# A change to a kernel

A Trainium2 kernel in raw Bass. Each change is traced through the code before it is run; then its result is given, and at the end why.

## The inputs

From the reference program:

~~~python
D_MODEL = 1024
BATCH = 1
SEQ = 256
DEPTH = 2
HEAD_DIM = 64
N_HEAD_SLOTS = D_MODEL // HEAD_DIM
MIX_WIDTH = N_HEAD_SLOTS * HEAD_DIM
HEADS_PER_MIXER = N_HEAD_SLOTS // 2
KV_HEADS = 2
GROUP = HEADS_PER_MIXER // KV_HEADS
HQ = HEADS_PER_MIXER * HEAD_DIM
KVW = KV_HEADS * HEAD_DIM
Q_BLOCK = 128
NSA_CMP_LEN = 32
NSA_CMP_STRIDE = 16
NSA_SEL_LEN = 64
NSA_SEL_TOP = 8
NSA_WINDOW = 512
NSA_FORCE = 1e4
SWA_WINDOW = 128
MOBA_BLOCK = 256
MOBA_TOP = 3
MOBA_Q_CHUNK = 32
REL_BUCKETS = 32
REL_MAX_DIST = 128
D_FF = ((8 * D_MODEL // 3 + 255) // 256) * 256
RMS_EPS = 1e-6
NEG = -1e30
AB_WIDTH = HQ + 6 * KVW + 3 * HEADS_PER_MIXER + HQ + 2 * KVW
CD_WIDTH = HQ + 2 * KVW + 3 * HQ
N_EVEN = (DEPTH + 1) // 2
N_ODD = DEPTH // 2
DEPTH_2 = 1
MIX_WIDTH_2 = D_MODEL
ATTN_WIDTH = MIX_WIDTH_2 // 2
N_Q_HEADS = ATTN_WIDTH // HEAD_DIM
N_KV_HEADS = 2
KV_WIDTH = N_KV_HEADS * HEAD_DIM
TOK_WIDTH = MIX_WIDTH_2 - ATTN_WIDTH
N_TOK_HEADS = TOK_WIDTH // HEAD_DIM
CHUNK = 128
def setup_inputs(seed=0):
    out = dict(first_inputs(seed))
    for name, value in second_inputs(seed + 1).items():
        if name != "x":
            out[name + "_2"] = value
    return out
def setup_inputs(seed=0):
    import zlib
    import numpy as np
    out = dict(_drawn_inputs(seed))
    spreads = {}
    factors = {'swa_sinks': 8.0,
     'b_ada_2': 5.744,
     'g_norm1_2': 5.083,
     'g_q_2': 8.0,
     'g_k_2': 8.0,
     'g_tok_v_2': 8.0,
     'b_s_2': 8.0,
     'g_attn_out_2': 7.397,
     'g_tok_out_2': 7.247,
     'g_norm2_2': 5.274,
     'b_conv_2': 8.0}
    for name, (base, spread) in spreads.items():
        noise = np.random.default_rng([zlib.crc32(name.encode()), seed]).standard_normal(out[name].shape)
        drawn = base * np.exp(spread * noise) if base else spread * noise
        out[name] = __import__('jax').numpy.asarray(drawn.astype(out[name].dtype))
    for name, factor in factors.items():
        out[name] = (out[name] * factor).astype(out[name].dtype)
    return out
~~~

## The kernel

This version passes the check below. Parts that the changes do not touch are left out, as marked.

~~~python
import math
from contextlib import ExitStack
import numpy as np
import concourse.bass as bass
from concourse import mybir
F32 = mybir.dt.float32
F32R = mybir.dt.float32r
ALU = mybir.AluOpType
ACT = mybir.ActivationFunctionType
AX = mybir.AxisListType.X
P = 128
D = 1024
KT = D // P
S = 256
QT = S // P
HD = 64
H = 8
G = 2
FF = 2816
FT = FF // P
REL = 32
NCMP, CLEN, CSTR = 15, 32, 16
EPS = 1e-6
BIG = 1e30
UW = 1024
COPIES = 16
RING = 6
MW = 3 * D
HW = S + 2
# ... lines 30 to 33 left out
for _name, _n in (("ab", AB_UNITS), ("f0", FFN_UNITS), ("cd", CD_UNITS), ("f1", FFN_UNITS),
                  ("sb", SB_UNITS), ("f2", FFN_UNITS)):
# ... lines 36 to 38 left out
CONST = {}
_c = 0
for _name, _n in (("ident", P), ("ones", P), ("cmpmask", QT * 16), ("rowvalid", QT), ("select", P), ("headmask", H),
                  ("blockones", P), ("rot", P), ("tri", P), ("neg1", P), ("cos", S), ("sin", S),
                  ("stickmask", 3 * P)):
# ... lines 44 to 62 stand in the diff
                      ("f0", ((2, SCALE), (2, SHIFT), (1, GATE), (3, SCALE), (3, SHIFT))),
# ... lines 64 to 69 left out
    JOBS_END[_name] = len(JOBS)
# ... lines 71 to 76 left out
def shape_constants():
    c = np.zeros((P, CONST_COLS), np.float32)
    def put(name, a):
        at, n = CONST[name]
# ... lines 81 to 122 left out
    rel = np.zeros((REL + 2, 768), np.float32)
    rel[rel_bucket(far), np.arange(512)] = -1.0
# ... lines 125 to 129 left out
        self.sem, self.n, self.i, self.per = sem, 0, None, 0
# ... lines 131 to 142 left out
def build_program(nc, A):
    with ExitStack() as ctx:
        def sb(name, shape, dt=F32):
            return ctx.enter_context(nc.sbuf_tensor(name, shape, dt))
        def sem(name):
            return ctx.enter_context(nc.semaphore(name))
        x = sb("x", [P, KT, S])
        hH = sb("hH", [P, KT, HW], F32R)
        hL = sb("hL", [P, KT, HW], F32R)
        raw = sb("raw", [P, RING, UW])
        wH = sb("wH", [P, RING, UW], F32R)
        wL = sb("wL", [P, RING, UW], F32R)
        modbuf = sb("modbuf", [P, 4, D])
        crow = sb("crow", [P, 2, D])
# ... lines 157 to 159 left out
        vt = sb("vt", [P, QT, 5, P])
        strips = sb("strips", [P, 8, S, 2])
        wst = strips[:, 0:2, :, :].rearrange("p a s j -> p (a s j)").rearrange("p (h c) -> p h c", h=H)
        bc = sb("bc", [P, QT, 16, H])
        otok = sb("otok", [P, QT, D])
        tt = otok[:, :, :].rearrange("p q (k s) -> p (q k) s", s=S)
        cw = otok[:, :, :].rearrange("p q n -> p (q n)").rearrange("p (l e) -> p l e", e=HD)
        sn = sb("sn", [P, 2, 512])
        pr = sb("pr", [P, 2, 512])
        pt = sb("pt", [P, 2, 512])
        sq = sb("sq", [P, 2, 512])
        lnms = sb("lnms", [P, S])
        rstd = sb("rstd", [P, S])
        aH = sb("aH", [P, 4, S], F32R)
        aL = sb("aL", [P, 4, S], F32R)
        gwH = sb("gwH", [P, KT, 24], F32R)
        gwL = sb("gwL", [P, KT, 24], F32R)
        con = sb("con", [P, CONST_COLS])
        par = sb("par", [P, PARAM_COLS])
        mv = sb("mv", [P, 6, KT])
        sc1 = sb("sc1", [P, 6, KT])
# ... lines 181 to 197 left out
        bank = [ctx.enter_context(nc.psum_tensor(f"bank{i}", [P, 512], F32)) for i in range(8)]
# ... lines 199 to 201 left out
        def param(name, rows=P):
            at, n = PARAM[name]
            return par[0:rows, at:at + n]
        def strip(n, cols=slice(0, S)):
            return strips[:, n // 2, cols, n % 2]
        ident, ones = const("ident"), const("ones")
        normw = param("normw").rearrange("p (n k) -> p n k", k=KT)
        modb = param("modb").rearrange("p (m j) -> p m j", j=24)
# ... lines 210 to 213 left out
        rel = strips[0:REL + 2, 0:2, :, :].rearrange("p a s j -> p (a s j)")[:, 0:768]
        hot_cmp = proj[:, 9:13, :].rearrange("p a s -> p (a s)")
        par_landed = sem("par_landed")
        con_landed = sem("con_landed")
        x_landed = [sem(f"x_landed{i}") for i in range(2)]
        rel_landed = sem("rel_landed")
        hot_landed = sem("hot_landed")
        raw_full = [sem(f"raw_full{i}") for i in range(RING)]
        hi_ready = [sem(f"hi_ready{i}") for i in range(3)]
        lo_ready = [sem(f"lo_ready{i}") for i in range(3)]
        unit_used = [sem(f"unit_used{i}") for i in range(3)]
# ... lines 225 to 227 left out
        mod_used = sem("mod_used")
        c_landed = sem("c_landed")
        shift_psum = sem("shift_psum")
        kc_zero = sem("kc_zero")
        cw_landed = sem("cw_landed")
        table_half = sem("table_half")
# ... lines 234 to 236 left out
        misc_psum = sem("misc_psum")
        misc_taken = sem("misc_taken")
        sq_ready = sem("sq_ready")
        pair_ready = sem("pair_ready")
        sq_used = sem("sq_used")
        rstd_ready = sem("rstd_ready")
# ... lines 243 to 249 stand in the diff
        unit_scaled = sem("unit_scaled")
        proj_done = sem("proj_done")
        v_psum = sem("v_psum")
# ... lines 253 to 266 left out
        gw_ready = sem("gw_ready")
# ... lines 268 to 303 left out
        act_done = sem("act_done")
# ... lines 305 to 322 left out
        mixf_ready = sem("mixf_ready")
# ... lines 324 to 332 stand in the diff
        SCALED0 = {"cd": 0, "sb": 18}
# ... lines 334 to 380 left out
        gates_f = sq[0:24, 1, S:2 * S]
# ... lines 382 to 394 left out
        def proj_bank(phase, e):
            if phase == "ab":
                return bank[3] if e == 2 else bank[4 + AB_NUMBER[e] % 2]
            if e in (2, 3):
                return bank[e - 2]
            last = NPROJ[phase] - e
            return bank[4 + e % 2] if last > 2 or phase == "sb" else bank[4 - last]
# ... lines 402 to 414 left out
        def jobs_of(phase, t):
            if phase == "f2":
                return 0
# ... lines 418 to 428 stand in the diff
                return 16 * ((d - JOBS_END["start"]) // 2 + 1)
            return 16 * ((d - JOBS_END["ab"]) // 4 + 1)
        def job_buffer(d):
# ... lines 432 to 434 left out
            if d < JOBS_END["ab"]:
                n = (d - JOBS_END["start"]) % 2
                return modbuf[:, n, :], mod_full[n], job_value(d)
            n = (d - JOBS_END["ab"]) % 4
# ... lines 439 to 444 stand in the diff
        Y_UNIT = {"cd": BASE["cd"] + 18, "sb": BASE["sb"] + 14}
        FIDX = {"ab": 0, "f0": 1, "f1": 2, "f2": 3}
        def wait_y(eng, phase, b):
# ... lines 448 to 451 left out
            else:
                wait_unit(eng, 23 if phase == "ab" else BASE[phase] + 3 * FT - 1)
# ... lines 454 to 460 stand in the diff
        @block.sync
        def _(sp):
# ... lines 463 to 484 stand in the diff
                while Cursor.job < n:
# ... lines 486 to 522 stand in the diff
            for n in range(2):
                for g in range(G):
                    sp.dma_start(cw_values[n][g * HD:(g + 1) * HD],
                                 A["cmp_w"][1][:, n * CLEN // 2:(n + 1) * CLEN // 2]).then_inc(cw_landed, 16)
# ... lines 527 to 554 left out
            for e in range(2, SB_UNITS):
                load_unit(BASE["sb"] + e + RING)
                jobs_upto(JOBS_END["f1"] + min(KT, 2 * e // 3))
                if e == 2:
                    sp.dma_start(wst, A["w_s"]).then_inc(wst_landed, 16)
            ffn("f2")
            for b in range(4):
                sp.wait_ge(out_ready, b + 1)
                sp.dma_start(A["out"][:, 2 * b:2 * b + 2, :], tt[:, 2 * b:2 * b + 2, :]).then_inc(out_stored, 16)
# ... lines 564 to 573 stand in the diff
                pool.dma_start(strips[a:P:8].rearrange("p a s j -> p a (s j)"), diag).then_inc(strips_landed, 16)
        @block.scalar
        def _(act):
            chain = Count(act_done)
            def link(ins):
# ... lines 579 to 595 stand in the diff
                while hi.at < min(n, N_UNITS):
                    split_high(hi.at)
                    hi.at += 1
            def norm_rstd(n):
                act.wait_ge(sq_used, 4 * n + 4)
                link(nc.scalar.activation(lnms[:, :], bank[6][:, 0:S], ACT.Ln, bias=epst[:, 0:1], scale=1.0 / D))
                nc.scalar.activation(rstd[:, :], lnms[:, :], ACT.Exp, scale=-0.5).then_inc(rstd_ready, 1)
            def squares(n, ready, src):
                if n > 0:
# ... lines 605 to 626 stand in the diff
                                     ACT.Copy).then_inc(sh_ready, 1)
            def raw_high(a, k):
                act.wait_ge(x_ready, KT * (a - 1) + k + 1)
                nc.scalar.activation(hH[:, k, 0:S], x[:, k, :], ACT.Copy, scale=sc1[:, a, k:k + 1]).then_inc(hH_ready, 1)
# ... lines 631 to 650 left out
            def unit_column(phase, e, scale=1.0):
                wait_unit(act, BASE[phase] + e)
                nc.scalar.activation(ucol[:, e % 2:e % 2 + 1], proj_bank(phase, e)[:, S:S + 1], ACT.Copy,
                                     scale=scale).then_inc(ucol_ready, 1)
# ... lines 655 to 675 left out
            def ffn(phase, norm, a):
# ... lines 677 to 732 left out
                if phase == "f0":
                    act.wait_ge(c_landed, 32)
                    nc.scalar.activation(crow[:, 1, :], crow[:, 1, :], ACT.Silu).then_inc(csil_ready, 1)
# ... lines 736 to 738 left out
            nc.scalar.preload_act_table_set("natural_log_exp_and_others")
# ... lines 740 to 761 stand in the diff
                if b >= 4:
                    act.wait_ge(pt_psum, b - 3)
                for q, (lo, up) in enumerate(((0, P), (P, 3 * P))):
                    last = nc.scalar.activation(dst[:, lo:up], src[:, lo:up], ACT.Exp, bias=nm[:, b, q:q + 1],
                                                scale=-1.0, accum_out=sm[:, b, q:q + 1])
                last.then_inc(prob_ready, 1)
                if b >= 16:
                    h = ab_head(b)
                    nc.scalar.activation(sinkx[:, h, :], nm[:, b, :], ACT.Exp,
                                         bias=param("sinks")[:, h:h + 1]).then_inc(sink_exp, 1)
# ... lines 772 to 781 left out
            def ab_features_high(f):
# ... lines 783 to 786 left out
                dst = aH[:, f, :] if f < 4 else hH[:, f - 4, 0:S]
                nc.scalar.activation(dst, ab_o_bank(f)[:, 0:S], ACT.Copy).then_inc(fT_high, 1)
# ... lines 789 to 799 stand in the diff
                else:
# ... lines 801 to 808 stand in the diff
            ab_take(7)
# ... lines 810 to 983 left out
        def _(dve):
            chain = Count(dve_done)
            def link(ins):
# ... lines 987 to 1000 stand in the diff
                while lo.at < min(n, N_UNITS):
                    split_low(lo.at)
                    lo.at += 1
# ... lines 1004 to 1020 left out
            def jobs_upto(n):
                while lo.job < n:
                    do_job(lo.job)
                    lo.job += 1
            def take(name):
                dve.wait_ge(misc_psum, misc[name] + 1)
            def taken(ins):
                ins.then_inc(misc_taken, 1)
# ... lines 1029 to 1036 left out
            def norm_a(a):
# ... lines 1038 to 1040 left out
                for k in range(KT):
                    ins = V.scalar_tensor_tensor(out=tt[:, k, :], in0=x[:, k, :], scalar=scale[:, k:k + 1],
# ... lines 1043 to 1045 left out
            def add_pair(n, b):
                buf = squares_buffer(n, b)
                dve.wait_ge(sq_ready, 4 * n + b + 1)
                V.tensor_tensor(buf[:, 0:S], buf[:, 0:S], buf[:, S:2 * S], ALU.add).then_inc(pair_ready, 1)
# ... lines 1050 to 1137 left out
            def ffn(phase, m):
# ... lines 1139 to 1143 left out
                def step(t):
# ... lines 1145 to 1159 left out
                    else:
# ... lines 1161 to 1173 left out
                        for n in range(2):
                            z = sq[:, t % 2, n * S:(n + 1) * S]
                            dst = pr[:, t % 2, n * S:(n + 1) * S]
                            ins = V.scalar_tensor_tensor(out=dst[:, 0:S - 1], in0=z[:, 1:S],
# ... lines 1178 to 1203 left out
            dve.wait_ge(par_landed, 16)
            link(V.tensor_scalar(nsink[:, :], param("sinks"), -1.0, None, ALU.mult))
# ... lines 1206 to 1208 left out
            V.scalar_tensor_tensor(out=sc1[:, 4:6, :], in0=modb[:, 4:6, KT:2 * KT], scalar=1.0, in1=normw[:, 8:10, :],
                                   op0=ALU.add, op1=ALU.mult)
# ... lines 1211 to 1268 stand in the diff
                win = bass.AP(base_ap.tensor, base_ap.offset, [list(base_ap.ap[0]), [1, CLEN], [CSTR, NCMP]])
                V.tensor_tensor(pt[:, n, :].rearrange("p (l n) -> p l n", n=16)[:, :, 0:NCMP], win,
                                bcast(param("pe").unsqueeze(2), [P, CLEN, NCMP]), ALU.add).then_inc(kpe_ready, 1)
# ... lines 1272 to 1282 left out
            def ab_weigh(s):
                t, sums = ab_heads(s)[0], sm[:, 2 * s:2 * s + 2, :]
                if s < 8:
                    dve.wait_ge(prob_ready, 2 * s + 2)
                    link(V.reciprocal(sums, sums))
                    gates = gt[:, :, :].rearrange("p q (g t j) -> p t j g q", g=G, j=3)[:, t, 1 + s % 2]
                    ins = V.tensor_tensor(sums, sums, gates, ALU.mult)
# ... lines 1290 to 1313 left out
            for s in range(AB_STEPS):
# ... lines 1315 to 1340 left out
                if s == 3:
                    take("cscore")
                    for q in range(QT):
# ... lines 1344 to 1346 left out
                        ins = V.tensor_tensor(dst, src, bias, ALU.add)
# ... lines 1348 to 1383 left out
            for e in range(18):
# ... lines 1385 to 1391 stand in the diff
                take_unit("cd", e, CD_SCALE[e])
# ... lines 1393 to 1493 left out
            link(V.tensor_scalar(qgain[:, 0:1], param("gqk")[:, 0:1], 0.125, None, ALU.mult))
# ... lines 1495 to 1500 left out
                        link(V.tensor_scalar(out, src, param("gqk")[:, 1:2], None, ALU.mult))
# ... lines 1502 to 1548 left out
            for q in range(QT):
                ins = V.tensor_tensor(otok[:, q, 0:512].rearrange("p (h d) -> p h d", d=HD),
# ... lines 1551 to 1582 left out
        @block.tensor
# ... lines 1584 to 1591 stand in the diff
                return mm(out, lhs_l, rhs_h, start=False, stop=stop, skip_group_check=True)
            def misc_free(name):
                if misc[name] > 0:
                    pe.wait_ge(misc_taken, misc[name])
            def sum_square(n, b):
                if b == 0 and n >= 1:
                    pe.wait_ge(rstd_ready, n)
# ... lines 1599 to 1608 left out
            def norm_sums(name):
                for b in range(4):
                    sum_square(NORMS.index(name), b)
            def project(phase, e):
# ... lines 1613 to 1616 left out
                slot = p % RING
# ... lines 1618 to 1710 left out
            def keep_clock(bk, n):
                for _ in range(n):
                    mm(bk[:, 384:512], ident, ones, start=True, stop=True, skip_group_check=True)
            def ffn(phase, a):
# ... lines 1715 to 1732 left out
                def down(t, i=None):
# ... lines 1734 to 1736 left out
                    slot = p % RING
# ... lines 1738 to 1759 left out
            def scores(a, h, qtile, ktile):
                r = slice((h // 4) * HD, (h // 4 + 1) * HD)
                q, k = proj[r, qtile + h % 4, :], proj[r, ktile, :]
                bk = bank[4 + slot_of(a)]
# ... lines 1764 to 1820 stand in the diff
                misc_free(name)
                win = pt[:, n, :].rearrange("p (l n) -> p l n", n=16)
# ... lines 1823 to 1834 left out
            def ab_project(e):
                n = AB_NUMBER[e]
                if n >= 2:
                    pe.wait_ge(proj_done, n - 1)
                unit_ready(e)
                slot = e % RING
# ... lines 1841 to 1870 stand in the diff
                if s == 0:
# ... lines 1872 to 1892 left out
            def ab_pv(s):
                t, _, _, vcol = ab_heads(s)
# ... lines 1895 to 1902 left out
                cols = [slice(i * HD, (i + 1) * HD) for i in range(2)]
# ... lines 1904 to 1915 left out
            def ab_out(e):
# ... lines 1917 to 1923 left out
                slot = e % RING
                for m in range(KT):
                    last = three(bank[2 + m // 2][:, (m % 2) * S:(m % 2 + 1) * S], wH[:, slot, m * P:(m + 1) * P],
                                 wL[:, slot, m * P:(m + 1) * P], high, low, kt == 0 and m % 2 == 0, kt == 7)
# ... lines 1928 to 1953 stand in the diff
                if s == 3:
                    misc_free("cscore")
# ... lines 1956 to 2000 left out
            def stick_z(h):
# ... lines 2002 to 2005 left out
                    pe.wait_ge(zabs_ready, h)
# ... lines 2007 to 2013 stand in the diff
                    pe.wait_ge(proj_done, PROJ0["cd"] + 15)
# ... lines 2015 to 2225 left out
    wga = w[:, cuts["ga"]:cuts["ga"] + 24]
# ... lines 2227 to 2258 left out
        put("modb", tiles(a["mod_b"][m // 2, m % 2]), at=24 * m)
    put("modb", tiles(a["b_ada_2"][0]), at=96)
    put("normw", tiles(a["norm_w"].reshape(-1)))
    put("normw", tiles(a["g_norm1_2"][0]), at=64)
    put("normw", tiles(a["g_norm2_2"][0]), at=72)
    put("normw", tiles(a["g_final_2"]), at=80)
    put("gout", tiles(a["g_attn_out_2"][0]))
    put("gout", tiles(a["g_tok_out_2"][0]), at=4)
    put("gqk", np.tile(a["g_q_2"][0], 2)[:, None])
    put("gqk", np.tile(a["g_k_2"][0], 2)[:, None], at=1)
    put("gtokv", np.tile(a["g_tok_v_2"], (P, 1)))
    put("sinks", np.tile(a["swa_sinks"], (P, 1)))
# ... lines 2271 to 2284 left out
        cols = matrices[m][:, j * P:(j + 1) * P]
        mods[n] = cols.reshape(KT, P, P).transpose(1, 0, 2).reshape(P, D) if n in ON_TENSOR else cols.T
    consts, hot_cmp, rel = shape_constants()
# ... lines 2288 to 2305 left out
    aps["table"] = nc.dram_tensor("bias_table", (P, 1024), F32, kind="Internal").ap()
# ... lines 2307 to 2311 left out
~~~

## The check

Each version is built for the chip and then run in the instruction-level simulator with its race detector on. The run must end, and the outputs must be finite and agree with the reference within bounds. A version can fail by a data race, a semaphore race, a deadlock, NaN or inf, wrong values, a read of memory that it has not written, or a refusal by the build. The simulator fills memory that was never written with NaN and refuses most reads of bytes that still belong to an earlier tile.

## Change 1, to the kernel above

~~~diff
--- before.py
+++ after.py
@@ -44,19 +44,20 @@
     CONST[_name] = (_c, _n)
     _c += _n
 CONST_COLS = _c
+CONST_START = CONST["cmpmask"][0]
 CONST_FIRST = CONST["blockones"][0]
 PARAM = {}
 _c = 0
-for _name, _n in (("c", KT), ("modb", 6 * 24), ("normw", 11 * KT), ("relblock", 32),
-                  ("sinks", H), ("wga", KT * 24), ("pe", CLEN), ("gout", 8), ("gqk", 2),
+for _name, _n in (("c", KT), ("modb", 6 * 24), ("normw", 11 * KT), ("sinks", H),
+                  ("relblock", 32), ("wga", KT * 24), ("pe", CLEN), ("gout", 8), ("gqk", 2),
                   ("gtokv", HD), ("conv", FT * 8), ("bs", 4 * P)):
     PARAM[_name] = (_c, _n)
     _c += _n
 PARAM_COLS = _c
-PARAM_FIRST = PARAM["pe"][0]
+PARAM_FIRST = PARAM["relblock"][0]
 SHIFT, SCALE, GATE = range(3)
 MODS = [(0, part * KT + k) for k in range(KT) for part in (SCALE, SHIFT)]
-ON_TENSOR = [2 * k + 1 for k in (1, 3, 5, 6, 7)]
+ON_TENSOR = [2 * KT - 1]
 JOBS = [job for n, job in enumerate(MODS) if n not in ON_TENSOR]
 JOBS_END = {"start": len(JOBS)}
 for _name, _parts in (("ab", ((1, SCALE), (1, SHIFT), (0, GATE))),
@@ -243,7 +244,10 @@
         x_ready = sem("x_ready")
         y_ready = sem("y_ready")
         sh_ready = sem("sh_ready")
-        hf_ready = sem("hf_ready")
+        warm_ready = sem("warm_ready")
+        unit_full = [sem(f"unit_full{i}") for i in range(6)]
+        xr_ready = sem("xr_ready")
+        row_ready = sem("row_ready")
         hH_ready = sem("hH_ready")
         h_ready = sem("h_ready")
         ucol_ready = sem("ucol_ready")
@@ -324,9 +328,9 @@
         mixH_ready = sem("mixH_ready")
         out_ready = sem("out_ready")
         out_stored = sem("out_stored")
-        PAIRED = [1, 3, 5, 7, 10]
+        PAIRED = [0, 1, 3, 5, 7, 10]
         NORMS = ["A0", "B0", "A1", "B1", "A2", "B2", "A3", "B3", "A4", "A5", "A6"]
-        MISC = ["table", "gates", "bc", "gatesT", "cmpk", "cmpv", "vrep", "cscore"]
+        MISC = ["table", "bc", "gates", "gatesT", "cmpk", "cmpv", "vrep", "cscore"]
         misc = {name: i for i, name in enumerate(MISC)}
         PROJ0 = {"ab": 0, "cd": 13, "sb": 31}
         NPROJ = {"ab": 13, "cd": 18, "sb": 14}
@@ -418,11 +422,16 @@
             return 2 if t < 16 else TAIL_JOBS[t]
         strips_flat = strips[:, :, :, :].rearrange("p a s j -> p (a s j)")
         proj_flat = proj[:, :, :].rearrange("p a b -> p (a b)")
-        start_slots = [raw[:, 4, :], raw[:, 5, :], modbuf[:, 0, :], modbuf[:, 1, :], modbuf[:, 2, :], modbuf[:, 3, :],
-                       vt[:, :, :, :].rearrange("p q a b -> p (q a b)")[:, 0:D], proj_flat[:, 0:D], proj_flat[:, D:2 * D],
-                       strips_flat[:, D:2 * D], strips_flat[:, 2 * D:3 * D], strips_flat[:, 3 * D:4 * D],
-                       sn[:, :, :].rearrange("p a b -> p (a b)"), pr[:, :, :].rearrange("p a b -> p (a b)"),
-                       modbuf[:, 0, :], modbuf[:, 2, :]]
+        start_units = [vt[:, :, :, :].rearrange("p q a b -> p (q a b)")[:, 0:D], sn[:, :, :].rearrange("p a b -> p (a b)"),
+                       pr[:, :, :].rearrange("p a b -> p (a b)")]
+        start_values = modbuf[:, 1:4, :]
+        start_units += [start_values[:, c, :] for c in range(3)]
+        start_slots = [raw[:, q, :] for q in range(RING)]
+        start_slots += [modbuf[:, 0, :], proj_flat[:, 0:D], proj_flat[:, D:2 * D], strips_flat[:, D:2 * D],
+                        strips_flat[:, 2 * D:3 * D], raw[:, 2, :], raw[:, 3, :], raw[:, 4, :], raw[:, 5, :],
+                        strips_flat[:, 3 * D:4 * D]]
+        raw_freed = [1, 2, 12, 13, 14, 15]
+        warm = rstd[:, 0:P]
         ON_VECTOR = [n for n in range(2 * KT) if n not in ON_TENSOR]
         def job_value(d):
             if d < JOBS_END["ab"]:
@@ -439,6 +448,8 @@
             return modbuf[:, n, :], job_full[n], job_value(d)
         def cls(p):
             return p % 3, p // 3 + 1
+        def split_count(p):
+            return p // 3 - 1
         def wait_unit(eng, p):
             c, n = cls(p)
             eng.wait_ge(unit_used[c], n)
@@ -454,7 +465,9 @@
         def bcast(ap, shape):
             return ap.broadcast_to(shape)
         def squares_buffer(n, b):
-            return pr[:, b - 2, :] if n > 0 and b >= 2 else sq[:, b % 2, :]
+            if b >= 2:
+                return pr[:, b - 2, :] if n > 0 else pt[:, b - 2, :]
+            return sq[:, b, :]
         def wait_mods(eng, m, *parts):
             eng.wait_ge(mod_used, max(JOBS_DONE[m, part] for part in parts))
         block = ctx.enter_context(nc.Block())
@@ -463,22 +476,28 @@
             def load_unit(p):
                 if p >= N_UNITS:
                     return
-                c, n = cls(p)
+                c = p % 3
                 slot = p % RING
-                if p >= RING:
-                    sp.wait_ge(lo_ready[c], n - 2)
+                if p >= 2 * RING:
+                    sp.wait_ge(lo_ready[c], split_count(p - RING))
+                else:
+                    sp.wait_ge(mod_used, raw_freed[slot])
                 sp.dma_start(raw[:, slot, :], A["weights"][p]).then_inc(raw_full[slot], 16)
             def load_job(d):
                 if d >= JOBS_END["ab"] + 4:
                     sp.wait_ge(mod_used, d - 3)
                 elif d >= JOBS_END["start"] + 2:
                     sp.wait_ge(mod_used, d - 1)
+                else:
+                    sp.wait_ge(unit_used[d - JOBS_END["start"]], 1)
                 dst, landed, _ = job_buffer(d)
                 sp.dma_start(dst, A["mods"][d + len(ON_TENSOR)]).then_inc(landed, 16)
             def load_start_job(q):
-                if q >= 14:
-                    sp.wait_ge(mod_used, ON_VECTOR.index((2, 4)[q - 14]) + 1)
+                if 11 <= q < 15:
+                    sp.wait_ge(mod_used, q - 8)
                 sp.dma_start(start_slots[q], A["mods"][q]).then_inc(start_full[q], 16)
+            def load_start_unit(e):
+                sp.dma_start(start_units[e], A["weights"][e]).then_inc(unit_full[e], 16)
             class Cursor:
                 job = JOBS_END["start"]
             def jobs_upto(n):
@@ -486,37 +505,36 @@
                     load_job(Cursor.job)
                     Cursor.job += 1
             sp.dma_start(par[:, 0:PARAM_FIRST], A["params"][:, 0:PARAM_FIRST]).then_inc(par_landed, 16)
+            sp.dma_start(con[:, 0:CONST_START], A["consts"][:, 0:CONST_START]).then_inc(con_landed, 16)
+            sp.dma_start(rel, A["rel"]).then_inc(rel_landed, 16)
             for half in range(2):
                 ks = slice(half * KT // 2, (half + 1) * KT // 2)
                 sp.dma_start(x[:, ks, :], A["xT"][:, ks, :]).then_inc(x_landed[half], 16)
-                if half == 0:
-                    sp.dma_start(crow[:, 0, :], bass.AP(A["c"].tensor, 0, [[0, P], [1, D]])).then_inc(c_landed, 16)
+            sp.dma_start(crow[:, 0, :], bass.AP(A["c"].tensor, 0, [[0, P], [1, D]])).then_inc(c_landed, 16)
             load_start_job(0)
-            sp.dma_start(con[:, 0:CONST_FIRST], A["consts"][:, 0:CONST_FIRST]).then_inc(con_landed, 16)
+            load_start_unit(0)
             load_start_job(1)
-            load_unit(0)
+            load_start_unit(1)
+            load_start_job(15)
             load_start_job(2)
+            load_start_unit(2)
             load_start_job(3)
-            load_unit(1)
-            load_start_job(4)
-            load_start_job(5)
-            sp.dma_start(rel, A["rel"]).then_inc(rel_landed, 16)
-            load_start_job(6)
-            load_start_job(7)
-            load_unit(2)
-            for q in (8, 9, 10, 11, 12, 13, 15, 14):
+            for e in range(3, 6):
+                load_start_unit(e)
+            for q in range(4, 15):
                 load_start_job(q)
-            load_unit(3)
+            load_unit(6)
             sp.dma_start(hot_cmp, A["hot_cmp"]).then_inc(hot_landed, 16)
-            for p in range(4, RING):
-                load_unit(p)
             sp.dma_start(par[:, PARAM_FIRST:], A["params"][:, PARAM_FIRST:]).then_inc(par_landed, 16)
-            for p in range(6, 8):
-                load_unit(p)
+            sp.dma_start(con[:, CONST_START:CONST_FIRST], A["consts"][:, CONST_START:CONST_FIRST]).then_inc(con_landed, 16)
+            load_unit(7)
+            load_unit(8)
+            load_unit(9)
+            sp.wait_ge(unit_used[2], 2)
             sp.wait_ge(h_ready, KT)
             for g in range(G):
                 sp.dma_start(cw[g * HD:(g + 1) * HD], A["cmp_w"][0]).then_inc(cw_landed, 16)
-            for p in range(8, 12):
+            for p in range(10, 12):
                 load_unit(p)
             jobs_upto(JOBS_END["start"] + 2)
             sp.wait_ge(misc_psum, misc["bc"] + 1)
@@ -564,10 +582,12 @@
             sp.wait_ge(out_stored, 64)
         @block.gpsimd
         def _(pool):
+            nc.gpsimd.memset(warm, 1.0).then_inc(warm_ready, 1)
             nc.gpsimd.memset(kc[:, :, :], 0.0).then_inc(kc_zero, 1)
             nc.gpsimd.memset(epst[:, :], EPS).then_inc(eps_ready, 1)
             pool.wait_ge(table_out, 16)
-            pool.wait_ge(h_ready, KT)
+            pool.wait_ge(mod_used, JOBS_END["start"])
+            pool.wait_ge(shift_psum, 1)
             for a in (0, 4, 1, 5, 2, 6, 3, 7):
                 diag = bass.AP(A["table"].tensor, 2 * (P - 1 - a),
                                [[8 * 1024 - 2 * 8, COPIES], [1024, 8], [1, 2 * S]])
@@ -579,17 +599,17 @@
                 chain.inc(ins)
                 act.wait_ge(chain.sem, chain.now())
             class Cursor:
-                at = 0
+                at = RING
             hi = Cursor()
             def split_high(p, i=None):
                 c, n = cls(p)
                 slot = p % RING
                 if i is None:
-                    act.wait_ge(raw_full[slot], 16 * (p // RING + 1))
-                    if p >= RING:
+                    act.wait_ge(raw_full[slot], 16 * (p // RING))
+                    if p >= 2 * RING:
                         act.wait_ge(unit_used[c], n - 2)
                 else:
-                    act.wait_ge(raw_full[slot], i * 16 + 16 * (p // RING + 1))
+                    act.wait_ge(raw_full[slot], i * 16 + 16 * (p // RING))
                     act.wait_ge(unit_used[c], i * 2 + (n - 2))
                 nc.scalar.activation(wH[:, slot, :], raw[:, slot, :], ACT.Copy).then_inc(hi_ready[c], 1)
             def split_upto(n):
@@ -605,22 +625,26 @@
                     act.wait_ge(sq_used, 4 * n)
                 for b in range(4):
                     ready(b)
-                    if n == 0 and b >= 2:
-                        act.wait_ge(sq_used, b - 1)
                     nc.scalar.activation(squares_buffer(n, b), src(b), ACT.Square).then_inc(sq_ready, 1)
             def norm_a(a):
                 n = NORMS.index(f"A{a}")
                 squares(n, lambda b: act.wait_ge(x_landed[b // 2], 16) if a == 0 else act.wait_ge(x_ready, KT * (a - 1) + 2 * b + 2),
                         lambda b: xfl[:, b * 512:(b + 1) * 512])
                 norm_rstd(n)
-            def first_high(k):
-                act.wait_ge(hf_ready, k + 1)
+            def first_row(k):
+                act.wait_ge(xr_ready, k // 2 + 1)
+                act.wait_ge(mod_used, ON_VECTOR.index(2 * k) + 1)
                 if 2 * k + 1 in ON_TENSOR:
                     act.wait_ge(shift_psum, ON_TENSOR.index(2 * k + 1) + 1)
-                    link(nc.scalar.activation(mv[:, 0, k:k + 1], bank[7][:, k * HD:k * HD + 1], ACT.Identity,
+                    link(nc.scalar.activation(mv[:, 0, k:k + 1], bank[6][:, S:S + 1], ACT.Identity,
                                               bias=modb[:, 0, k:k + 1]))
-                nc.scalar.activation(hH[:, k, 0:S], tt[:, k, :], ACT.Identity,
-                                     bias=mv[:, 0, k:k + 1]).then_inc(hH_ready, 1)
+                else:
+                    act.wait_ge(mod_used, ON_VECTOR.index(2 * k + 1) + 1)
+                nc.scalar.activation(tt[:, k, :], tt[:, k, :], ACT.Identity, bias=mv[:, 0, k:k + 1],
+                                     scale=sc1[:, 0, k:k + 1]).then_inc(row_ready, 1)
+            def first_high(k):
+                act.wait_ge(row_ready, k + 1)
+                nc.scalar.activation(hH[:, k, 0:S], tt[:, k, :], ACT.Copy).then_inc(hH_ready, 1)
             def shift_high(a):
                 wait_mods(act, a, SHIFT)
                 nc.scalar.activation(hH[:, :, S:HW], bcast(mv[:, a, :].unsqueeze(2), [P, KT, 2]),
@@ -740,22 +764,20 @@
             act.wait_ge(par_landed, 16)
             act.wait_ge(eps_ready, 1)
             norm_a(0)
-            first_high(0)
-            split_upto(2)
-            first_high(1)
-            nc.scalar.activation(gwH[:, :, :].rearrange("p k n -> p (k n)"), param("wga"),
-                                 ACT.Copy).then_inc(gw_ready, 1)
-            first_high(2)
-            split_upto(3)
-            first_high(3)
+            first_row(0)
             act.wait_ge(misc_psum, misc["table"] + 1)
             for n in range(2):
-                nc.scalar.activation(pt[:, n, :], bank[n][:, :], ACT.Copy).then_inc(misc_taken if n else table_half, 1)
+                nc.scalar.activation(pt[:, n, :], bank[(2, 7)[n]][:, :],
+                                     ACT.Copy).then_inc(misc_taken if n else table_half, 1)
+            first_high(0)
+            for k in range(1, 7):
+                first_row(k)
+                first_high(k)
             act.wait_ge(table_half, 1)
             act.wait_ge(misc_taken, misc["table"] + 1)
             act.dma_start(A["table"], pt[:, :, :].rearrange("p a b -> p (a b)")).then_inc(table_out, 16)
-            for k in range(4, KT):
-                first_high(k)
+            first_row(7)
+            first_high(7)
             def ab_exp(b):
                 src, dst = ab_neg_tile(b), ab_prob_tile(b)
                 act.wait_ge(neg_ready, b + 1)
@@ -789,11 +811,13 @@
             def ab_take(e):
                 n = AB_NUMBER[e]
                 take_proj("ab", e, proj[:, AB_TILE[n], :], -0.125 if AB_TILE[n] >= 5 else 1.0)
-            split_upto(4)
-            for e in range(3):
+            split_upto(7)
+            for e in range(2):
                 ab_take(e)
-                split_upto(5 + e)
-            split_upto(9)
+            act.wait_ge(par_landed, 32)
+            nc.scalar.activation(gwH[:, :, :].rearrange("p k n -> p (k n)"), param("wga"),
+                                 ACT.Copy).then_inc(gw_ready, 1)
+            ab_take(2)
             for q in range(QT):
                 if q == 0:
                     act.wait_ge(v_psum, 1)
@@ -801,8 +825,9 @@
                     wait_unit(act, 5)
                 nc.scalar.activation(vt[:, q, 0:3, :], bank[q][:, 0:384].rearrange("p (c n) -> p c n", c=3),
                                      ACT.Copy).then_inc(vab_ready, 1)
+            split_upto(10)
+            ab_take(6)
             split_upto(11)
-            ab_take(6)
             act.wait_ge(misc_psum, misc["gatesT"] + 1)
             nc.scalar.activation(small[:, 0:48], bank[7][:, 0:48], ACT.Exp, scale=-1.0).then_inc(misc_taken, 1)
             split_upto(12)
@@ -987,14 +1012,14 @@
                 chain.inc(ins)
                 dve.wait_ge(chain.sem, chain.now())
             class Cursor:
-                at = 0
+                at = RING
                 job = 0
             lo = Cursor()
             V = nc.vector
-            def split_low(p, i=None):
-                c, n = cls(p)
+            def split_low(p):
+                c = p % 3
                 slot = p % RING
-                dve.wait_ge(hi_ready[c], n if i is None else i * 2 + n)
+                dve.wait_ge(hi_ready[c], split_count(p))
                 V.tensor_tensor(wL[:, slot, :], raw[:, slot, :], wH[:, slot, :].bitcast(F32),
                                 ALU.subtract).then_inc(lo_ready[c], 1)
             def split_upto(n):
@@ -1211,58 +1236,45 @@
             V.tensor_tensor(gw1[:, 0:4, :], modb[:, 0:4, 2 * KT:24], nw[:, :, 1], ALU.mult)
             V.tensor_copy(gw1[:, 4:6, :], modb[:, 4:6, 2 * KT:24])
             link(V.tensor_copy(mv[:, :, :], modb[:, :, 0:KT]))
-            def first_rows(k):
-                dve.wait_ge(mod_used, ON_VECTOR.index(2 * k) + 1)
-                V.scalar_tensor_tensor(out=tt[:, k, :], in0=x[:, k, :], scalar=sc1[:, 0, k:k + 1],
-                                       in1=rstd[:, :], op0=ALU.mult, op1=ALU.mult).then_inc(hf_ready, 1)
+            def first_norm(b):
+                V.tensor_tensor(tt[:, 2 * b:2 * b + 2, :], x[:, 2 * b:2 * b + 2, :],
+                                bcast(rstd[:, :].unsqueeze(1), [P, 2, S]), ALU.mult).then_inc(xr_ready, 1)
             def first_low(k):
                 dve.wait_ge(hH_ready, k + 1)
-                V.scalar_tensor_tensor(out=hL[:, k, 0:S], in0=tt[:, k, :], scalar=mv[:, 0, k:k + 1],
-                                       in1=hH[:, k, 0:S].bitcast(F32), op0=ALU.add, op1=ALU.subtract
-                                       ).then_inc(h_ready, 1)
+                V.tensor_tensor(hL[:, k, 0:S], tt[:, k, :], hH[:, k, 0:S].bitcast(F32),
+                                ALU.subtract).then_inc(h_ready, 1)
+            for b in range(4):
+                add_pair(0, b)
+            jobs_upto(1)
+            dve.wait_ge(rstd_ready, 1)
+            first_norm(0)
             jobs_upto(2)
-            dve.wait_ge(rstd_ready, 1)
-            first_rows(0)
-            split_upto(1)
+            first_norm(1)
+            jobs_upto(3)
+            first_norm(2)
+            first_norm(3)
+            jobs_upto(4)
             first_low(0)
-            jobs_upto(3)
-            first_rows(1)
-            split_upto(2)
-            jobs_upto(4)
             first_low(1)
-            jobs_upto(5)
-            first_rows(2)
-            jobs_upto(6)
-            dve.wait_ge(gw_ready, 1)
-            V.tensor_tensor(gwL[:, :, :].rearrange("p k n -> p (k n)"), param("wga"),
-                            gwH[:, :, :].rearrange("p k n -> p (k n)").bitcast(F32), ALU.subtract).then_inc(gw_ready, 1)
-            first_low(2)
-            first_rows(3)
-            split_upto(3)
-            jobs_upto(7)
-            first_low(3)
-            jobs_upto(8)
-            first_rows(4)
-            jobs_upto(9)
-            first_low(4)
-            first_rows(5)
-            jobs_upto(10)
-            first_low(5)
-            first_rows(6)
-            jobs_upto(11)
+            jobs_upto(JOBS_END["start"])
+            for k in range(2, 6):
+                first_low(k)
+            split_upto(7)
             first_low(6)
-            first_rows(7)
             first_low(7)
-            split_upto(4)
-            take("gates")
-            taken(V.tensor_copy(gates_f, bank[7][0:24, 0:S]))
-            split_upto(5)
             take("bc")
+            dve.wait_ge(con_landed, 32)
             link(V.tensor_scalar(bc[:, :, :, :].rearrange("p q n h -> p (q n h)"), bank[2][:, 0:S], -1.0, None,
                                  ALU.mult))
             cmask = bcast(const("cmpmask").rearrange("p (q n) -> p q n", q=QT).unsqueeze(3), [P, QT, 16, H])
             taken(V.tensor_tensor(bc[:, :, :, :], bc[:, :, :, :], cmask, ALU.add))
-            split_upto(6)
+            dve.wait_ge(gw_ready, 1)
+            V.tensor_tensor(gwL[:, :, :].rearrange("p k n -> p (k n)"), param("wga"),
+                            gwH[:, :, :].rearrange("p k n -> p (k n)").bitcast(F32), ALU.subtract).then_inc(gw_ready, 1)
+            split_upto(8)
+            take("gates")
+            taken(V.tensor_copy(gates_f, bank[7][0:24, 0:S]))
+            split_upto(9)
             def compressed_input(e, n):
                 dve.wait_ge(proj_done, e + 1)
                 base_ap = proj[:, e, :]
@@ -1385,7 +1397,7 @@
                 if e == 16:
                     neg_scores(24, MOBA_ORDER[0])
                 if e == 17:
-                    dve.wait_ge(con_landed, 32)
+                    dve.wait_ge(con_landed, 48)
                     stick_in(0)
                     values(VALUES["cd"][16])
                     break
@@ -1584,8 +1596,8 @@
         def _(pe):
             mm = nc.tensor.matmul
             def unit_ready(p, i=None):
-                c, n = cls(p)
-                pe.wait_ge(lo_ready[c], n if i is None else i * 2 + n)
+                n = split_count(p)
+                pe.wait_ge(lo_ready[p % 3], n if i is None else i * 2 + n)
             def three(out, lhs_h, lhs_l, rhs_h, rhs_l, start, stop):
                 mm(out, lhs_h, rhs_h, start=start, stop=False, skip_group_check=True)
                 mm(out, lhs_h, rhs_l, start=False, stop=False, skip_group_check=True)
@@ -1764,57 +1776,67 @@
                 mm(bk[:, 0:P], q[:, 0:P], k[:, 0:P], start=True, stop=True, skip_group_check=True)
                 mm(bk[:, P:3 * P], q[:, P:2 * P], k, start=True, stop=True,
                    skip_group_check=True).then_inc(scores_psum, 1)
-            pe.wait_ge(par_landed, 16)
             def shift_product(q):
-                k = MODS[q][1]
                 pe.wait_ge(start_full[q], 16)
                 for n in range(KT):
-                    last = mm(bank[7][:, k * HD:(k + 1) * HD], start_slots[q][:, n * P:(n + 1) * P],
+                    last = mm(bank[6][:, S:S + HD], start_slots[q][:, n * P:(n + 1) * P],
                               bcast(cvec[:, n:n + 1], [P, HD]), start=(n == 0), stop=(n == KT - 1),
                               skip_group_check=True)
                 last.then_inc(shift_psum, 1)
-            def first_products(e, ks):
-                if ks[0] == 0:
-                    unit_ready(e)
-                for k in ks:
-                    pe.wait_ge(h_ready, k + 1)
-                    cols = slice(k * P, (k + 1) * P)
-                    last = three(proj_bank("ab", e)[:, 0:S], wH[:, e, cols], wL[:, e, cols], hH[:, k, 0:S], hL[:, k, 0:S],
-                                 k == 0, k == KT - 1)
-                if ks[-1] == KT - 1:
+            def first_columns(e, k):
+                if k == 0:
+                    pe.wait_ge(unit_full[e], 16)
+                pe.wait_ge(row_ready, k + 1)
+                last = mm(proj_bank("ab", e)[:, 0:S], start_units[e][:, k * P:(k + 1) * P], tt[:, k, :],
+                          start=(k == 0), stop=(k == KT - 1), skip_group_check=True)
+                if k == KT - 1:
                     last.then_inc(unit_used[e], 1)
+            def first_values(k):
+                if k == 0:
+                    for e in range(3, 6):
+                        pe.wait_ge(unit_full[e], 16)
+                cols = slice(k * P, (k + 1) * P)
+                for q in range(QT):
+                    out = bank[q][:, 0:384].rearrange("p (c n) -> p c n", c=3)
+                    row = tt[:, k, q * P:(q + 1) * P]
+                    if q == 0 or k < KT - 1:
+                        last = mm(out, row, start_values[:, :, cols], start=(k == 0), stop=(k == KT - 1),
+                                  skip_group_check=True)
+                        if k == KT - 1:
+                            last.then_inc(v_psum, 1)
+                    else:
+                        for c in range(3):
+                            mm(out[:, c], row, start_values[:, c, cols], start=False, stop=True,
+                               skip_group_check=True).then_inc(unit_used[c], 1)
+            pe.wait_ge(warm_ready, 1)
+            for _ in range(5):
+                mm(bank[0][:, 384:512], warm, warm, start=True, stop=True, skip_group_check=True)
             pe.wait_ge(con_landed, 16)
-            norm_sums("A0")
-            keep_clock(bank[2], 8)
-            shift_product(3)
-            first_products(0, (0,))
-            first_products(0, (1,))
-            first_products(1, (0, 1))
             pe.wait_ge(rel_landed, 16)
             for half in range(2):
-                out = bank[half][:, :].rearrange("p (n j) -> p n j", j=2)
+                out = bank[(2, 7)[half]][:, :].rearrange("p (n j) -> p n j", j=2)
                 for j in range(2):
                     last = mm(out[:, :, j], rel[:, 512 + j * P:512 + (j + 1) * P], rel[:, half * S:(half + 1) * S], start=True, stop=True,
                               skip_group_check=True)
             last.then_inc(misc_psum, 1)
-            first_products(0, (2,))
-            first_products(1, (2,))
-            shift_product(7)
+            norm_sums("A0")
+            keep_clock(bank[0], 12)
+            pe.wait_ge(par_landed, 16)
             for e in range(2):
-                first_products(e, (3,))
-            first_products(2, (0, 1, 2, 3))
+                first_columns(e, 0)
+            pe.wait_ge(rstd_ready, 1)
+            shift_product(15)
+            first_columns(2, 0)
+            keep_clock(bank[0], 3)
             for e in range(3):
-                first_products(e, (4,))
-            shift_product(11)
-            for e in range(3):
-                first_products(e, (5,))
-            shift_product(13)
-            for e in range(3):
-                first_products(e, (6,))
-            shift_product(15)
-            keep_clock(bank[2], 4)
-            for e in range(3):
-                first_products(e, (7,))
+                first_columns(e, 1)
+            first_values(0)
+            first_values(1)
+            keep_clock(bank[6], 6)
+            for k in range(2, KT):
+                for e in range(3):
+                    first_columns(e, k)
+                first_values(k)
             def compress(name, n):
                 pe.wait_ge(cw_landed, 32 if n == 0 else 96)
                 pe.wait_ge(kpe_ready, n + 1)
@@ -1841,30 +1863,11 @@
                 H3 = wH[:, slot, :].rearrange("p (k n) -> p k n", k=KT)
                 L3 = wL[:, slot, :].rearrange("p (k n) -> p k n", k=KT)
                 for k in range(KT):
+                    if e == RING:
+                        pe.wait_ge(h_ready, k + 1)
                     last = three(proj_bank("ab", e)[:, 0:S], H3[:, k], L3[:, k], hH[:, k, 0:S], hL[:, k, 0:S], k == 0,
                                  k == KT - 1)
                 last.then_inc(unit_used[e % 3], 1)
-            def ab_values():
-                for c in range(3):
-                    unit_ready(3 + c)
-                for q in range(QT):
-                    out = bank[q][:, 0:384].rearrange("p (c n) -> p c n", c=3)
-                    for k in range(KT):
-                        cols = slice(k * P, (k + 1) * P)
-                        h, l = hH[:, k, q * P:(q + 1) * P], hL[:, k, q * P:(q + 1) * P]
-                        mm(out, h, wH[:, 3:6, cols], start=(k == 0), stop=False, skip_group_check=True)
-                        mm(out, l, wH[:, 3:6, cols], start=False, stop=False, skip_group_check=True)
-                        if q == 0 or k < KT - 1:
-                            last = mm(out, h, wL[:, 3:6, cols], start=False, stop=(k == KT - 1), skip_group_check=True)
-                        else:
-                            for c in range(3):
-                                last = mm(out[:, c], h, wL[:, 3 + c, cols], start=False, stop=True,
-                                          skip_group_check=True)
-                                if c < 2:
-                                    last.then_inc(unit_used[c], 1)
-                    if q == 0:
-                        last.then_inc(v_psum, 1)
-                last.then_inc(unit_used[2], 1)
             def ab_scores(s):
                 t, qt, kt, _ = ab_heads(s)
                 pe.wait_ge(proj_done, AB_NUMBER[{5: 7, 9: 12}[qt - t] + t] + 1)
@@ -1928,26 +1931,27 @@
                     if kt == 7 and m in (1, 3, 5):
                         last.then_inc(y_ready, 1)
                 last.then_inc(unit_used[e % 3], 1)
-            pe.wait_ge(hH_ready, KT)
-            pe.wait_ge(gw_ready, 2)
-            for k in range(KT):
-                last = three(bank[7][0:24, 0:S], gwH[:, k], gwL[:, k], hH[:, k, 0:S], hL[:, k, 0:S], k == 0, k == KT - 1)
-            last.then_inc(misc_psum, 1)
+            misc_free("bc")
             pe.wait_ge(hot_landed, 16)
+            pe.wait_ge(par_landed, 32)
             hot = hot_cmp.rearrange("p (g q) -> p g q", g=4)
             for q in range(QT):
                 for g in range(4):
                     last = mm(bank[2][:, q * P + g * 32:q * P + (g + 1) * 32], hot[:, g, q * P:(q + 1) * P],
                               param("relblock"), start=True, stop=True, skip_group_check=True)
             last.then_inc(misc_psum, 1)
-            ab_values()
             ab_project(6)
+            pe.wait_ge(gw_ready, 2)
+            for k in range(KT):
+                last = three(bank[7][0:24, 0:S], gwH[:, k], gwL[:, k], hH[:, k, 0:S], hL[:, k, 0:S], k == 0, k == KT - 1)
+            last.then_inc(misc_psum, 1)
+            ab_project(7)
             misc_free("gatesT")
             for q in range(QT):
                 last = nc.tensor.transpose(bank[7][:, q * 24:(q + 1) * 24], gates_f[:, q * P:(q + 1) * P],
                                            const("ident", 24)[:, 0:24])
             last.then_inc(misc_psum, 1)
-            ab_project(7)
+            pe.wait_ge(con_landed, 32)
             for s in range(AB_STEPS):
                 if s < 12:
                     ab_scores(s)
@@ -2007,7 +2011,7 @@
                 mm(bk[:, 0:S], k[:, 0:P], q, start=True, stop=True, skip_group_check=True)
                 mm(bk[:, S:3 * P], k[:, P:S], q[:, P:S], start=True, stop=True,
                    skip_group_check=True).then_inc(z_psum, 1)
-            pe.wait_ge(con_landed, 32)
+            pe.wait_ge(con_landed, 48)
             base = BASE["cd"]
             for e in range(18):
                 if e == 16:
~~~

### Trace

1. Hunks in order.
- Constants and parameters: CONST_START is added, PARAM_FIRST moves to "relblock", ON_TENSOR becomes [15], so there are 15 start jobs.
- Semaphores: hf_ready goes; warm_ready, unit_full, xr_ready and row_ready come.
- PAIRED gains norm 0; MISC swaps "bc" and "gates".
- Slots: weights 0..5 go unsplit into vt, sn, pr and modbuf 1..3; start jobs sit in raw 0..5, modbuf 0, proj and strips. `split_count`, `squares_buffer` and the SP load order are new.
- Pool: warm memset, new strips gate.
- ACT: first_row and first_high on tt; table from banks 2 and 7; gwH later.
- DVE: first_norm, first_low, add_pair(0, b); lo starts at 6; con_landed 48.
- PE: first_columns, first_values, one shift product in bank 6, clock-keeping in banks 0 and 6; bc before gates.

2. Are start slots overwritten early? `if 11 <= q < 15: sp.wait_ge(mod_used, q - 8)`: q=11 reuses raw 2 after count 3, which is job 2; q=14 reuses raw 5 after count 6, job 5. `raw_freed = [1, 2, 12, 13, 14, 15]` then gates units 6..11: slot 0 after job 0, slot 2 after job 11, slot 5 after job 14. All agree.

3. Do split counts agree with six units never split? Unit 6 gives 6//3-1=1, unit 8 gives 1, unit 9 gives 2, and both cursors start at RING. `raw_full` for unit 6 is 16*(6//6)=16. Unit 12 needs unit_used[0] >= 3: first_columns(0) gives 1, first_values(7) gives 2, unit 6 gives 3. Its load waits lo_ready[0] >= 1, the split of unit 6. `split_low` loses its i argument; its callers in loops are left out.

4. Can modbuf 1 be reloaded under first_values? Job 16 waits only unit_used[1] >= 1, met by first_columns(1, 7), before the last values products read modbuf 1. However, SP earlier executes `sp.wait_ge(unit_used[2], 2)`, and that increment sits on the last matmul of first_values(7). TensorE matmuls complete in program order, so all reads are finished. The same wait, with h_ready 8, protects tt from the cw loads that alias otok.

5. Other aliases. The vt copy for q=0 waits v_psum 1, after the last read of unit 0. The table copy into pt follows norm_rstd on ACT, which waits sq_used 4, so the squares in pt are consumed. `warm` shares rstd, but ACT writes rstd after the sums, which PE issues after the warm matmuls. Strips 3D:4D holds job 15, and Pool waits shift_psum 1 plus all 15 vector jobs. hot_cmp starts at flat column 2304 of proj, past the 2048 used.

6. Is there a wait cycle? DVE reaches jobs_upto(4) before first_low(0); first_row(1) needs mod_used 4, which is met. SP needs mod_used 6 for q=14, and DVE then goes to 15. first_row(7) needs mod_used 15 and shift_psum 1. Unit 6 is then split by ACT and DVE, and PE passes first_values and issues bc, whose inputs SP has loaded. DVE takes bc, then waits gw_ready 1, which ACT gives after ab_take(0) and ab_take(1). gates needs gw_ready 2; ab_project(7) needs ab_take(2) and unit 7. None depends backward.

7. The misc order: table 1, bc 2, gates 3, gatesT 4. PE waits misc_taken 1 before bc, which also frees bank 7 for gates; gatesT waits 3. Takes on DVE come in the same order.

8. Shared landing semaphores. The second params and consts DMAs are issued after mod_used 6. The second vector job follows rstd_ready, which follows PE's con_landed 16, and DVE waits par_landed 16 at the start. So 16 cannot be met by the second DMA. The third consts DMA is in left-out lines, so its order against wait 32 is not shown.

9. The moved parameters: wga is read after par_landed 32 on ACT, and on DVE after gw_ready. relblock is read on PE after 32. sinks stays in the first part. cmpmask is read after con_landed 32. The new matmuls take fp32 operands of at most 384 output columns, within one bank.

10. PSUM banks. Banks 0 and 1 hold one values group each; the idle matmuls in bank 0 stop before first_values(0). In bank 6 the A0 sums occupy 0:256, read by norm_rstd, and PE waits `rstd_ready, 1` before shift_product(15) writes columns 256:320. Then comes `keep_clock(bank[6], 6)`, writing 384:512 of the same bank, after first_values(1), thus after row_ready 2. ACT reads `bank[6][:, S:S + 1]` in first_row(7). Is that read ordered with those six matmuls?

11. The waits of first_row(7) are xr_ready 4, mod_used 15 and shift_psum 1. The first two come from DVE, which by then has waited only on rstd_ready, hH_ready and loads. SP's waits before q=14 are on mod_used. shift_psum 1 is raised by the matmul before keep_clock. On the PE side, keep_clock waits for nothing of ACT's beyond row_ready 2. So no edge orders the read after, or before, the six writes.

12. Columns differ, so values are safe: start=True clears written bits, not data. But the Trainium skill's PSUM page says a TensorE write and a ScalarE read in one bank and quadrant collide even at disjoint columns, and must be guarded by bank. In the removed code each shift_product into bank 7 followed products waiting on h_ready, hence on the earlier ACT read; here that guard is absent.

13. Would they overlap in time? The read needs eleven further vector jobs after count 4, while keep_clock follows a few products after row 2. In usual timing the read comes well later, so a detector that looks only at coincident accesses, or only at bytes, sees nothing.

14. Weighing: buffer reuse, counts and progress all close on printed lines. The one open fault is bank 6, between keep_clock and first_row(7), unordered on every schedule though unlikely to coincide. The forecast is a data race by bank conflict, with a pass nearly as likely should the check judge by bytes or by actual overlap.

Verdict before the run: it fails with a data race (chance of passing: 48 in 100).

### Result

The version failed with a data race.

~~~text
PsumBankConflict: PSUM bank conflict (core 0): Activation READ(bank6) and the earlier PE WRITE(bank6) both use PSUM bank 6, partitions 0-31, and nothing orders them: the earlier instruction is PE instruction #52 and engine Activation is only synchronized with PE instructions through #35.
Prior Instruction I-5217 :  PE Matmult out=[dt.float32@bank6_set+384:[[512, 128], [1, 128]]] in=[dt.float32@con_set+128:[[1834, 128], [1, 128]], dt.float32@con_set:[[1834, 128], [1, 128]]] start_tensor_calc=True stop_tensor_calc=True tile_size=(128, 128) tile_position=(0, 0) 
Current Instruction I-976 : ACT Activation wait:S[shift_psum]>=1 out=[dt.float32@mv_set+7:[[48, 128], [1, 1]]] in=[dt.float32@bank6_set+256:[[512, 128], [1, 1]], dt.float32@par_set+15:[[1266, 128], [1, 1]], 1, 0] func=ActivationFunctionType.Identity  update:S[act_done]++1
~~~

## Trying a fix

Steps 10 to 12 found this fault: PE #35 is the last matmul of `shift_product(15)`, and #52 (out bank6+384) is the last of `keep_clock(bank[6], 6)`. The Activation read at bank6+256 is `first_row(7)`. The idle matmuls need a bank with no unordered reader; bank 2 is such a bank.

~~~diff
--- before.py
+++ after.py
@@ -1833,5 +1833,5 @@
             first_values(0)
             first_values(1)
-            keep_clock(bank[6], 6)
+            keep_clock(bank[2], 6)
             for k in range(2, KT):
                 for e in range(3):
~~~

ACT copies the table out of bank 2 before `first_row(1)`, whose `row_ready` 2 PE has awaited, so the six writes follow that read. Banks 3, 4 and 5 stay untouched, and so do the open values groups in 0 and 1. The next bank 2 reader is DVE, after the bc `misc_psum`. After `shift_product(15)`, bank 6 is then left alone by the idle matmuls. The remaining risk is a second fault, such as the third `con_landed` increment, whose issue is not printed. Chance of passing: 77 in 100.

The patched version passed the check.

The pass shows the conflict gone from every access the run made; the patched version was not run on a chip. The patch cures the fault: it adds no wait and keeps all six idle matmuls. Bank 7 would also serve, since ACT empties it before `row_ready` 2. One matmul per `sum_square` and the order of the third `con_landed` increment are likely but not shown.

## Why change 1 failed

The skill's PSUM page and the message give the rule: two engines must be ordered per bank and quadrant, even at disjoint columns.

Before the change the idle matmuls wrote bank 2, not the shift products' bank 7. The shift products there after the first followed `h_ready` waits, and so followed the earlier ACT reads.

A chip would be harmed if the accesses overlapped: the page gives an error and wrong read data. Overlap is unlikely (not run).

The trace in hindsight. Steps 10 and 11 found the exact pair and the missing edge.

Step 11 is false in "has waited only on rstd_ready, hH_ready and loads": DVE also waits `sq_ready` in `add_pair`, an ACT increment, so the conclusion stands. Step 12 is false in "each shift_product into bank 7 followed products": `shift_product(3)` came before any product; the other four did follow.

The result settles step 13's doubt: this checker objects to missing order, without needing shared bytes. Step 6's need of `ab_take(2)` rests on the left-out `AB_NUMBER`, and step 8 leaves the third consts DMA open; the pass of the patched version shows no failure there. Step 14 is therefore false in "buffer reuse, counts and progress all close on printed lines".

To carry over. When matmuls, fillers included, go into a PSUM bank and quadrant that another engine also reads or writes, check that waits, direct or through other engines, order each such access after or before each of those matmuls; disjoint columns do not help.
